# A change to a kernel

A Trainium2 kernel in raw Bass. Each change is traced through the code before it is run; then its result is given, and at the end why.

## The inputs

From the reference program:

~~~python
D_MODEL = 1024
BATCH = 1
SEQ = 256
DEPTH = 1
HG_HEADS = 4
HG_KDIM = 128
HG_VDIM = 128
HG_F = HG_HEADS * HG_KDIM
HG_V = HG_HEADS * HG_VDIM
HG_CHUNK = 64
MLA_HEADS = 8
MLA_NOPE = 64
MLA_ROPE = 32
MLA_VDIM = 64
MLA_QK = MLA_NOPE + MLA_ROPE
MLA_Q_RANK = 256
MLA_KV_RANK = 128
ATTN_BLOCK = 128
ROPE_THETA = 10000.0
N_GROUPS = 8
EXPERTS_PER_GROUP = 8
N_EXPERTS = N_GROUPS * EXPERTS_PER_GROUP
TOP_K = 2
D_EXPERT = 256
MOE_BLOCK = 128
PLE_DIM = 256
EPS = 1e-6
IN_WIDTHS = (HG_F, HG_F, HG_F, HG_V, HG_V, MLA_Q_RANK, MLA_KV_RANK, MLA_ROPE, D_MODEL, D_MODEL)
D_IN = HG_F * 3 + HG_V * 2 + MLA_Q_RANK + MLA_KV_RANK + MLA_ROPE + 2 * D_MODEL
GRID_W = 64
CTX_LEN = 256
CONV_W = 1024
CONV_K = 3
N_HEADS = 16
HEAD_DIM = 64
ATTN_W = N_HEADS * HEAD_DIM
WIN_ROWS_MAX = 8
WIN_COLS = 16
ROPE_BASE = 10000.0
N_BRANCH = 2
IN_SIZES = [CONV_W] * 4 + [ATTN_W] * 4 + [D_MODEL] * N_BRANCH
IN_COLS = sum(IN_SIZES)
K_OFF = 4 * CONV_W + ATTN_W
V_END = 4 * CONV_W + 3 * ATTN_W
def setup_inputs(seed=0):
    out = dict(first_inputs(seed))
    for name, value in second_inputs(seed + 1).items():
        if name != "x":
            out[name + "_2"] = value
    return out
def setup_inputs(seed=0):
    import zlib
    import numpy as np
    out = dict(_drawn_inputs(seed))
    spreads = {}
    factors = {'mla_qa_norm': 3.095,
     'mla_kva_norm': 3.132,
     'q_norm': 4.651,
     'k_norm': 4.314,
     'b_rg': 13.382,
     'b_re': 24.449,
     'conv_b_2': 8.0,
     'rpb_2': 31.596,
     'hg_lb': 3.985,
     'ln_ple': 4.85,
     'b_mod_2': 3.412,
     'post_g_2': 3.894}
    for name, (base, spread) in spreads.items():
        noise = np.random.default_rng([zlib.crc32(name.encode()), seed]).standard_normal(out[name].shape)
        drawn = base * np.exp(spread * noise) if base else spread * noise
        out[name] = __import__('jax').numpy.asarray(drawn.astype(out[name].dtype))
    for name, factor in factors.items():
        out[name] = (out[name] * factor).astype(out[name].dtype)
    return out
~~~

## The kernel

This version passes the check below. Parts that the changes do not touch are left out, as marked.

~~~python
from contextlib import ExitStack
import numpy as np
import concourse.bass as bass
from concourse import mybir
F32 = mybir.dt.float32
I32 = mybir.dt.int32
U8 = mybir.dt.uint8
ALU = mybir.AluOpType
ACT = mybir.ActivationFunctionType
AX_X = mybir.AxisListType.X
P = 128
T = 256
TT = T // P
D = 1024
DK = D // P
EPS = 1e-6
GH, GK = 4, 128
F_FLOOR = float(np.exp(-20.0))
MH, NOPE, ROPE, VD = 8, 64, 32, 64
QK = NOPE + ROPE
QR, KVR = 256, 128
NG, EPG = 8, 8
FE = 256
SLOT = 64
ROUNDS = (T - NG) // SLOT + NG
COL_Q, COL_FF, COL_FB, COL_V, COL_OG = 0, 512, 1024, 1536, 2048
COL_CQ, COL_CKV, COL_GA, COL_GB = 2560, 2816, 2976, 4000
H2, HD = 16, 64
# ... lines 29 to 31 left out
LEVELS = [128, 64, 32, 16, 8, "base_fwd", "base_bwd", "diag"]
# ... lines 33 to 35 left out
for _name, _n in (("pre_g_2", 8), ("b_mod_2", 16), ("conv_w_2", 24), ("conv_b_2", 8), ("c_2", 8), ("c_ctx_2", 8),
                  ("ln_mix", 8), ("ln_ple", 8), ("mla_qa_norm", 2), ("mla_kva_norm", 1), ("hg_lb", 16)):
    VEC_ROWS[_name] = (_at, _n)
# ... lines 39 to 45 stand in the diff
NCONST = _at
def constants():
    c = np.zeros((P, NCONST), np.float32)
    def put(name, value):
        a, n = CONST_COLS[name]
        c[:, a:a + n] = value
    i = np.arange(P)
# ... lines 53 to 65 stand in the diff
    d = np.arange(P) % HD
# ... lines 67 to 73 stand in the diff
    inside = (kc[None, :] >= start[:, None]) & (kc[None, :] < start[:, None] + WIN)
    put("winmask", np.where(inside, 0.0, -1e30))
    put("invfreq", 10000.0 ** (-np.arange(16, dtype=np.float32) / np.float32(16)))
    put("iota_slot", np.arange(P) % SLOT)
# ... lines 78 to 90 left out
def build(nc, a, out):
    with ExitStack() as ctx:
        sems = {}
        def S(name):
            if name not in sems:
                sems[name] = ctx.enter_context(nc.semaphore(name))
            return sems[name]
        def sb(name, shape, dt=F32):
            return ctx.enter_context(nc.sbuf_tensor(name, shape, dt))
        ring = sb("ring", [P, RING, 2048])
        X = sb("X", [P, TT, D])
        HN = sb("HN", [P, TT, D])
        HT = sb("HT", [P, DK, T])
# ... lines 104 to 112 left out
        PG = sb("PG", [P, D])
        POSI = sb("POSI", [P, TT], I32)
        SM = sb("SM", [P, 1200])
        RT = sb("RT", [P, 16], I32)
# ... lines 117 to 138 left out
        def const(name):
            at, n = CONST_COLS[name]
            return CST[:, at:at + n]
        def vec(name, k=0, n=1):
            at = VEC_ROWS[name][0] + k
            return VEC[:, at:at + n]
        def over(ap, *shape):
            return ap.to_broadcast([P] + list(shape))
        ident = const("ident")
# ... lines 148 to 152 left out
        GATE = area(7168, 16, T)
# ... lines 154 to 161 left out
        QKM = area(M0 + 3648, 2, TT, MH * QK)
# ... lines 163 to 173 left out
        OTG = area(M0 + 2048, GH, T)
        OTM = area(M0 + 3072, GH, T)
# ... lines 176 to 179 left out
        PTR = area(5632, 2, T)
# ... lines 181 to 195 left out
        PLT = area(10240, DK, T)
        E0 = 3072
        GA = area(E0 + 12304, DK, T)
# ... lines 199 to 207 left out
        RAW = area(E0 + 16400, 2, 512)
# ... lines 209 to 215 left out
        YF = area(E0 + 10256, TT, D)
        MODT = small(16, 2)
        CC = small(DK, 32)
        CSG = small(DK, 2)
        ACOL = small(2, DK)
# ... lines 221 to 231 left out
        MX, NMX, SUM, RSM = small(2, 2), small(2, 2), small(2, 2), small(2, 2)
        NMX2, SUM2, RSM2 = small(4), small(4), small(4)
        GMX, GEXP, GSM, PGR = small(2), small(TT, 8), small(2), small(2)
        VAL, VMX, GOH = small(TT, 8), small(2), small(TT, 8)
        EL, EL2, M1, M2, O1, O2 = small(TT, 8), small(TT, 8), small(2), small(2), small(TT, 8), small(TT, 8)
        DLT, E2W, DEN, W1, W2 = small(2), small(2), small(2), small(2), small(2)
        WT = small(TT, 8)
# ... lines 239 to 243 left out
        B = [ctx.enter_context(nc.psum_tensor(f"bank{i}", [P, 512], F32)) for i in range(8)]
        def wcols(w, c0, n, k=DK):
# ... lines 246 to 249 left out
        def fill(src, name, feature=True, ncols=256):
# ... lines 251 to 279 left out
        NRA = len(results)
# ... lines 281 to 299 left out
        of = {}
# ... lines 301 to 307 left out
        emptied, _n = {}, {"dve": 0, "act": 0}
        for i, r in enumerate(results):
            e = EMPTIER[r[0]]
            _n[e] += 1
            emptied[i] = (e, _n[e])
        def ready_sem(i):
            return ("res_a", i + 1) if i < NRA else ("res_c", i - NRA + 1)
        def wait_result(eng, i):
# ... lines 316 to 321 stand in the diff
            return max((j for j in range(i) if bank_no[j] == bank_no[i]), default=None)
        PAIRS = EPG // 2
# ... lines 324 to 360 left out
        def slot_view(f):
            _, k, n = fills[f]
            return ring[:, slot_of(f), 0:k * n].rearrange("p (k n) -> p k n", k=k)
        EARLY, SMALL = 16 * 12, 16 * 11
        NORMS = ["x", "lat", "ctx", "qk", "o", "hm", "ple", "two", "y"]
        NORMED = [n for n in NORMS if n not in ("ple", "y")]
        TURNS = ["x", "ctx", "hm", "ple", "two"]
        def nth(tag, seq=NORMS):
            return seq.index(tag) + 1
        block = ctx.enter_context(nc.Block())
        @block.sync
        def _(sp):
# ... lines 373 to 381 left out
            def expert_dma(j, g, extra=False):
                kind, e, half = moe_order[j]
                dst = expert_slot(j, extra)
                arrived = S("arr_extra") if extra else S(f"arr_m{moe_slot(j)}")
                if kind == "down":
                    src = a["w2"][0, bass.ds(g * EPG + e, 1), :, :].rearrange("o (c p) n -> p (o c) n", p=P)
                    sp.dma_start(dst.rearrange("p (c n) -> p c n", c=2), src).then_inc(arrived, 16)
                else:
                    name = ("w1", "w3")[half]
                    src = a[name][0, bass.ds(g * EPG + e, 1), :, :].rearrange("o (p k) n -> p (o k) n", p=P)
# ... lines 392 to 416 left out
            rounds = sp.value_load(RT[0:1, 0:1], min_val=4, max_val=ROUNDS)
# ... lines 418 to 423 left out
            for f in range(NA, NA + NC_):
# ... lines 425 to 428 left out
                sp.dma_start(slot_view(f), fills[f][0]).then_inc(S(f"arr_a{slot_of(f)}"), 16)
            for t in range(TT):
                for half in range(2):
                    sp.wait_ge(S("final"), 2 * t + half + 1)
                    c = slice(512 * half, 512 * half + 512)
                    sp.dma_start(out[0, t * P:t * P + P, c], HN[:, t, c]).then_inc(S("stored"), 16)
# ... lines 435 to 438 left out
        def _(pe):
            def wait_bank(i):
# ... lines 441 to 469 stand in the diff
                        mm.then_inc(S("turned"), 1)
            def cols(tile):
                return lambda k, t: tile[:, t, k * P:k * P + P]
            pe.wait_ge(S("early_in"), EARLY)
            pe.wait_ge(S("early_in"), EARLY)
            pe.transpose(B[0][:, 0:NVEC], VROW[0:NVEC, :], ident[0:NVEC, 0:NVEC]).then_inc(S("vec_ps"), 1)
            pe.wait_ge(S("normed"), nth("x", NORMED))
# ... lines 477 to 524 left out
            def gate_product(n=1):
                for _ in range(n):
                    i, part = gate_halves.pop(0)
# ... lines 528 to 580 left out
            for n, lv in enumerate(LEVELS):
# ... lines 582 to 586 left out
                if n >= 3:
                    pe.wait_ge(S("gla_a"), n - 2)
                for st in range(TT):
                    bank = B[GLA_BANKS[n % 3] + st]
                    for h in range(GH):
                        tt = 1 - st if lv == 128 else st
                        q = QT if lv == "diag" else DEC[n % 2][0].rearrange("p (h t) -> p h t", h=GH)
# ... lines 594 to 600 stand in the diff
                if j >= 2:
                    pe.wait_ge(S("cT"), 2 * j - 2)
                for k in (2 * j, 2 * j + 1):
# ... lines 604 to 611 stand in the diff
                        mm = pe.matmul(B[tt][:, h * P:h * P + P], sc, V[:, st, h * P:h * P + P],
                                       start=(st == 0), stop=(st == TT - 1))
            mm.then_inc(S("gla_o_ps"), 1)
            for c in range(GH):
                for t in range(TT):
                    mm = pe.transpose(B[4 + c // 2][:, (c % 2) * T + t * P:(c % 2) * T + t * P + P],
                                      OM[:, t, c * P:c * P + P], ident)
# ... lines 619 to 627 stand in the diff
                    mm = pe.transpose(B[4 + c // 2][:, (c % 2) * T + t * P:(c % 2) * T + t * P + P],
# ... lines 629 to 643 stand in the diff
            for t in range(TT):
# ... lines 645 to 655 left out
            U, ONE = const("ustrict"), const("ones")[:, 0:P]
            pe.matmul(B[5][:, 0:8], U, GOH[:, 0, :], start=True, stop=True)
            pe.matmul(B[5][:, 8:16], ONE, GOH[:, 0, :], start=True, stop=False)
            pe.matmul(B[5][:, 8:16], U, GOH[:, 1, :], start=False, stop=True)
# ... lines 660 to 666 stand in the diff
                if r is FIRST:
# ... lines 668 to 671 left out
                else:
# ... lines 673 to 679 stand in the diff
                        mm = pe.matmul(B[0][:, k * SLOT:k * SLOT + SLOT], HN[:, t, k * P:k * P + P], SEL[:, t, 0:SLOT],
                                       start=(t == 0), stop=(t == TT - 1))
                mm.then_inc(S("gath_ps"), 1)
            def moe_round(r, first=False):
                def at(n, k):
                    return r * n + k
                def up(p):
                    bank = B[3 + p % 2]
                    if p >= 2:
                        pe.wait_ge(S("hid"), at(PAIRS, p - 1))
# ... lines 690 to 723 left out
                def down(p):
                    pe.wait_ge(S("hht"), at(PAIRS, p + 1))
                    for e in range(2):
# ... lines 727 to 729 left out
                        for c in range(2):
                            for half in range(2):
                                mm = pe.matmul(B[5][half * SLOT:half * SLOT + SLOT, :],
                                               HHT[:, p % 2, c, e * SLOT:e * SLOT + SLOT], w[:, c, half * 512:half * 512 + 512],
                                               start=(p == 0 and e == 0 and c == 0),
                                               stop=(p == PAIRS - 1 and e == 1 and c == 1))
                        mm.then_inc(S("moe_used"), 1)
# ... lines 737 to 746 stand in the diff
                for p in range(PAIRS):
                    if p + 2 == PAIRS:
                        pe.wait_ge(S("sel"), at(1, 2))
# ... lines 750 to 756 left out
                pe.wait_ge(S("yy"), at(1, 1))
                pe.wait_ge(S("gath"), at(1, 2))
                for t in range(TT):
                    for half in range(2):
                        rows = slice(half * SLOT, half * SLOT + SLOT)
# ... lines 762 to 772 stand in the diff
            pe.wait_ge(S("ctx_done"), len(CTX))
            pe.wait_ge(S("table"), 1)
# ... lines 775 to 807 stand in the diff
            def scores2(u):
# ... lines 809 to 829 left out
            for u in range(H2):
                if u + 1 < H2:
                    scores2(u + 1)
                if u % 2 == 0:
                    i, part = conv_out[u // 2]
# ... lines 835 to 837 left out
                for n in (2 * u, 2 * u + 1):
# ... lines 839 to 841 left out
                    for kt in range(4):
# ... lines 843 to 857 stand in the diff
        @block.scalar
        def _(act):
            def sumsq(src, tag):
# ... lines 861 to 863 left out
            def turned(tag, done, gain, dst=HT):
                for k in range(4, 8):
                    if k % 2 == 0:
                        act.wait_ge(S("turned"), 4 * nth(tag, TURNS) - 3 + k // 2)
                    nc.scalar.activation(dst[:, k, :], B[4 + k // 2][:, (k % 2) * T:(k % 2) * T + T], ACT.Copy,
                                         scale=gain(k)).then_inc(S(done), 1)
            for name, (row, n) in VEC_ROWS.items():
                v = a[name]
                if name == "b_mod_2":
                    src = v[0, 0:2048].rearrange("(r p) -> r p", p=P)
                elif name == "conv_w_2":
                    src = v[0].rearrange("k (r p) -> (k r) p", p=P)
                elif name == "hg_lb":
                    src = v.rearrange("d j (r p) -> (d j r) p", p=P)
                elif name == "c_ctx_2":
                    src = v.rearrange("(r p) -> r p", p=P)
                else:
                    src = v[0].rearrange("(r p) -> r p", p=P)
# ... lines 882 to 958 left out
            scale = QK ** -0.5
            def context_turned(j):
                act.wait_ge(S("turned"), 4 * nth("ctx", TURNS) - 3 + j)
                for k in (2 * j, 2 * j + 1):
                    nc.scalar.activation(HT[:, k, :], B[6 + j % 2][:, (k % 2) * T:(k % 2) * T + T], ACT.Identity,
                                         scale=ACOL[:, 1, k:k + 1], bias=MODT[:, k, 1:2]).then_inc(S("cT"), 1)
# ... lines 965 to 969 left out
            def mla_exp(h):
# ... lines 971 to 973 left out
                for t in range(TT):
                    nc.scalar.activation(PR[:, h % 2, t, :], B[4 + h % 2][:, t * T:t * T + T], ACT.Exp, scale=scale,
                                         bias=NMX[:, h % 2, t:t + 1], accum_out=SUM[:, h % 2, t:t + 1])\
# ... lines 977 to 1002 left out
            for n in range(2, len(LEVELS) - 1):
                gla_exp(n)
                if n in (3, 4, 6):
                    gate_copy({3: 5, 4: 6, 6: 7}[n], ACT.Copy)
            act.wait_ge(S("emptied_act"), emptied[of["gate"][-1]][1])
# ... lines 1008 to 1015 stand in the diff
            act.wait_ge(S("acol"), 1)
            context_turned(0)
# ... lines 1018 to 1025 stand in the diff
            act.dma_start(PRAW[:], a["p"][0, 0].rearrange("(t p) d -> p t d", p=P)).then_inc(S("p_in"), 16)
            act.wait_ge(S("emptied_dve"), emptied[of["out"][-1]][1])
            sumsq(X, "hm")
# ... lines 1029 to 1031 left out
            nc.scalar.activation(PTR.rearrange("p a t -> p (a t)"), B[6][:, :], ACT.Copy).then_inc(S("pT"), 1)
            def embedding(n):
                i = of["pp"][n]
                wait_result(act, i)
                nc.scalar.activation(PP[:, :, 256 * n:256 * n + 256], bank_of(i)[:, :].rearrange("p (t c) -> p t c", t=TT),
                                     ACT.Copy).then_inc(S("emptied_act"), 1)
# ... lines 1038 to 1046 left out
            def moe_round(r):
                def at(n, k):
                    return r * n + k
# ... lines 1050 to 1063 left out
                act.wait_ge(S("moe_used"), at(NM, NM))
                nc.scalar.activation(YY, B[5][:, :], ACT.Copy).then_inc(S("yy"), 1)
                if isinstance(r, int) and (r, 3) in CTX_AT:
                    context(CTX_AT[(r, 3)], B[6])
            def context(n, bank):
                act.wait_ge(S("ctx_ps"), n + 1)
                _, kind, c = CTX[n]
                (context_keys if kind == "kc" else context_values)(c, bank).then_inc(S("ctx_done"), 1)
            for r in range(3):
                moe_round(r)
            act.wait_ge(S("table"), 1)
# ... lines 1075 to 1081 stand in the diff
                act.wait_ge(S("ple_x"), n + 1)
                for t in range(TT):
                    ins = nc.scalar.activation(HN[:, t, 256 * n:256 * n + 256], X[:, t, 256 * n:256 * n + 256], ACT.Square,
                                               accum_out=SS2[:, t, n:n + 1])
                return ins
            act.wait_ge(S("sumsq"), nth("ple"))
            for n, i in enumerate(of["ple"]):
# ... lines 1089 to 1091 left out
                if n == 0:
                    act.wait_ge(S("rms"), nth("ple"))
                for t in range(TT):
                    ins = nc.scalar.activation(SG[:, n % 2, t, :], bank_of(i)[:, t * 256:t * 256 + 256], ACT.Sigmoid,
                                               scale=rs["ple"][:, t:t + 1])
                ins.then_inc(S("emptied_act"), 1)
                if n >= 1:
                    square_two(n - 1)
            square_two(3).then_inc(S("sumsq"), 1)
# ... lines 1101 to 1106 stand in the diff
                                     ACT.Sigmoid).then_inc(S("sig2"), 1)
            for name, dst in (("ga", GA), ("gb", GB)):
                for n, i in enumerate(of[name]):
                    wait_result(act, i)
                    nc.scalar.activation(dst[:, 2 * n:2 * n + 2, :].rearrange("p a t -> p (a t)"), bank_of(i)[:, :],
                                         ACT.Sigmoid).then_inc(S("emptied_act"), 1)
# ... lines 1113 to 1135 left out
            def turned_weights(n):
# ... lines 1137 to 1141 left out
                nc.scalar.activation(turned2(c, e)[:, :, t * P:t * P + P],
                                     B[6 + n % 2][:, :].rearrange("p (k q) -> p k q", k=4), ACT.Copy).then_inc(S("na_pt"), 1)
            exp2(0)
            exp2(1)
            for n in range(H2 * TT):
                if n + 2 < H2 * TT:
                    exp2(n + 2)
# ... lines 1149 to 1155 stand in the diff
        M_TMP_Q = area(M0 + 6720, 4, TT, MH * 16)
        def norm_rope(ve, link, s, tmp):
            x = QKM[:, s].rearrange("p t (h d) -> p (t h) d", h=MH)
            link(ve.tensor_tensor(x, x, over(RSH[:, 16 * s:16 * s + 16].unsqueeze(2), 16, QK), ALU.mult))
# ... lines 1160 to 1172 left out
        def _(pool):
# ... lines 1174 to 1181 left out
            for t in range(TT):
                dst = QKM[:, 1, t].rearrange("p (h d) -> p h d", h=MH)
# ... lines 1184 to 1202 left out
            for n, lv in enumerate(LEVELS[:-1]):
# ... lines 1204 to 1208 left out
                if isinstance(lv, int):
# ... lines 1210 to 1217 left out
                    ks = halves(dk)
# ... lines 1219 to 1263 left out
        def _(dve):
            V_ = nc.vector
            links = [0]
            def link(ins):
                links[0] += 1
                ins.then_inc(S("dve_chain"), 1)
                dve.wait_ge(S("dve_chain"), links[0])
# ... lines 1271 to 1282 left out
            def turned(tag, done, gain, ks=range(4), bias=None, first_bank=4, dst=HT):
                for k in ks:
                    if k % 2 == 0:
                        dve.wait_ge(S("turned"), 4 * nth(tag, TURNS) - 3 + k // 2)
                    src = B[first_bank + k // 2][:, (k % 2) * T:(k % 2) * T + T]
                    if bias is None:
                        V_.tensor_scalar(dst[:, k, :], src, gain(k), None, ALU.mult).then_inc(S(done), 1)
                    else:
                        V_.tensor_scalar(HT[:, k, :], src, gain(k), bias(k), ALU.mult, ALU.add).then_inc(S(done), 1)
# ... lines 1292 to 1308 left out
            V_.tensor_copy(CQ[:, :, :], tiles(i)).then_inc(S("emptied_dve"), 1)
            i = of["ckv"][0]
            wait_result(dve, i)
            V_.tensor_copy(CK[:, :, :], tiles(i)[:, :, 0:160]).then_inc(S("emptied_dve"), 1)
# ... lines 1313 to 1334 left out
                V_.tensor_copy(QKM[:, 0, :, 256 * n:256 * n + 256], tiles(i)).then_inc(S("emptied_dve"), 1)
# ... lines 1336 to 1354 left out
            V_.tensor_scalar(KQ, KQ, -1.0, float(np.pi / 2), ALU.mult, ALU.add).then_inc(S("ang"), 1)
# ... lines 1356 to 1398 left out
            scale = QK ** -0.5
# ... lines 1400 to 1409 left out
                V_.tensor_tensor_scan(FC[:, h, :], const("ones"), SF[:, h, :], 0.0, ALU.mult, ALU.add).then_inc(S("fsum"), 1)
                dve.wait_ge(S("fsum"), h + 1)
                V_.memset(BX[:, h, 0:1], 0.0)
                return V_.tensor_tensor_scan(BX[:, h, 1:T], const("ones")[:, 0:T - 1], SF[:, GH + h, 0:T - 1], 0.0,
                                             ALU.mult, ALU.add)
            def gla_operands(n):
                lv = LEVELS[n]
# ... lines 1417 to 1434 left out
            def gla_scores(n):
                lv = LEVELS[n]
                dve.wait_ge(S("gla_s"), n + 1)
# ... lines 1438 to 1443 stand in the diff
                    elif lv == 64:
# ... lines 1445 to 1451 stand in the diff
            for h in range(MH):
                if h + 1 < MH:
# ... lines 1454 to 1461 left out
                V_.tensor_tensor(OM[:, :, h * VD:h * VD + VD], B[h % 2][:, 0:TT * VD].rearrange("p (t v) -> p t v", t=TT),
                                 over(RSM[:, h % 2, :].unsqueeze(2), TT, VD), ALU.mult).then_inc(S("mla_o"), 1)
# ... lines 1464 to 1489 left out
                V_.tensor_tensor(pair(8, n), pair(8, n), bank_of(i)[:, :], ALU.mult).then_inc(S("emptied_dve"), 1)
# ... lines 1491 to 1493 left out
                V_.tensor_tensor(pair(0, n), pair(0, n), bank_of(i)[:, :], ALU.mult).then_inc(S("emptied_dve"), 1)
                dve.wait_ge(S("emptied_dve"), emptied[i][1])
                V_.tensor_tensor(pair(0, n), pair(0, n), pair(8, n), ALU.add).then_inc(S("merged"), 1)
            for n, i in enumerate(of["out"]):
                wait_result(dve, i)
                xs = X[:, :, 256 * n:256 * n + 256]
                V_.tensor_tensor(xs, xs, tiles(i), ALU.add).then_inc(S("emptied_dve"), 1)
# ... lines 1501 to 1519 left out
            V_.tensor_tensor(GEXP, g, over(GMX.unsqueeze(2), TT, 8), ALU.subtract).then_inc(S("gdiff"), 1)
            dve.wait_ge(S("group"), 1)
            for t in range(TT):
                link(V_.tensor_tensor(GEX, LGT[:, t, 8:72].rearrange("p (g e) -> p g e", g=NG),
                                      over(GOH[:, t, :].unsqueeze(2), NG, EPG), ALU.mult))
                link(V_.tensor_reduce(EL[:, t, :], GEX.rearrange("p g e -> p e g"), AX_X, ALU.add))
            link(first_max(EL, M1, O1))
# ... lines 1527 to 1543 stand in the diff
            link(V_.tensor_scalar(NR, CNT, 0.5, None, ALU.is_gt))
            for lot in range(1, T // SLOT):
                link(V_.scalar_tensor_tensor(out=NR, in0=CNT, scalar=SLOT * lot + 0.5, in1=NR, op0=ALU.is_gt, op1=ALU.add))
            link(V_.tensor_scalar(NR[:, 0:1], NR[:, 0:1], 1.0, None, ALU.max))
            link(V_.tensor_tensor_scan(ENDS, const("ones")[:, 0:8], NR, 0.0, ALU.mult, ALU.add))
# ... lines 1549 to 1568 left out
            def moe_round(r):
                def at(n, k):
                    return r * n + k
# ... lines 1572 to 1579 left out
                for p in range(PAIRS):
                    bank = B[3 + p % 2]
                    dve.wait_ge(S("moe_sig"), at(PAIRS, p + 1))
                    V_.tensor_tensor(SGM[:, p % 2], SGM[:, p % 2], bank[:, 0:FE], ALU.mult).then_inc(S("moe_silu"), 1)
                    if p == PAIRS - 1:
                        dve.wait_ge(S("gath_ps"), at(1, 2))
                        gathered()
                    dve.wait_ge(S("moe_silu"), at(PAIRS, p + 1))
                    V_.scalar_tensor_tensor(out=HHR[:, p % 2], in0=bank[:, FE:2 * FE], scalar=WPR[:, p:p + 1],
                                            in1=SGM[:, p % 2], op0=ALU.mult, op1=ALU.mult).then_inc(S("hid"), 1)
                    if p == 0:
                        dve.wait_ge(S("str"), at(1, 1))
# ... lines 1592 to 1604 stand in the diff
                moe_round(r)
            rounds = dve.value_load(RT[0:1, 0:1], min_val=4, max_val=ROUNDS)
            with dve.Fori(3, rounds) as r:
# ... lines 1608 to 1610 left out
            for n, i in enumerate(of["ple"]):
                dve.wait_ge(S("emptied_act"), emptied[i][1])
                link(V_.tensor_tensor(SG[:, n % 2], SG[:, n % 2], PP[:, :, 256 * n:256 * n + 256], ALU.mult))
                xs = X[:, :, 256 * n:256 * n + 256]
                V_.tensor_tensor(xs, xs, SG[:, n % 2], ALU.add).then_inc(S("ple_x"), 1)
# ... lines 1616 to 1622 stand in the diff
            V_.memset(UC[:, :, T + 1:T + 2], 0.0)
            def two(tile, n):
# ... lines 1625 to 1627 left out
            for n, i in enumerate(of["b"]):
                wait_result(dve, i)
                dve.wait_ge(S("emptied_dve"), emptied[of["za"][n]][1])
                V_.tensor_tensor(two(YA, n), two(YA, n), bank_of(i)[:, :], ALU.mult).then_inc(S("emptied_dve"), 1)
            for n, i in enumerate(of["xin"]):
                wait_result(dve, i)
                dve.wait_ge(S("emptied_act"), emptied[of["c"][n]][1])
# ... lines 1635 to 1637 left out
            dve.wait_ge(S("emptied_dve"), emptied[of["xin"][-1]][1])
# ... lines 1639 to 1646 left out
            for m in range(8):
                conv_chunk(m).then_inc(S("conv"), 1)
# ... lines 1649 to 1658 stand in the diff
                if m >= 4:
                    V_.tensor_tensor(dst, dst, RTM[:, m % 2, :], ALU.add).then_inc(S("roped"), 1)
                else:
                    link(V_.tensor_tensor(dst, dst, RTM[:, m % 2, :], ALU.add))
                    V_.tensor_scalar(dst, dst, s, None, ALU.mult).then_inc(S("roped"), 1)
            def conv_gate(n):
                i = of["yconv"][n]
                wait_result(dve, i)
                V_.tensor_tensor(two(GA, n), two(GA, n), bank_of(i)[:, :], ALU.mult).then_inc(S("emptied_dve"), 1)
# ... lines 1668 to 1681 left out
                V_.tensor_tensor(HT[:, c, :], B[0][:, 0:T], ZB[:, c, :], ALU.mult).then_inc(S("na_o"), 1)
# ... lines 1683 to 1698 left out
            for n, i in enumerate(of["yattn"]):
                wait_result(dve, i)
                V_.tensor_tensor(two(GB, n), two(GB, n), bank_of(i)[:, :], ALU.mult).then_inc(S("emptied_dve"), 1)
# ... lines 1702 to 1708 stand in the diff
                dve.wait_ge(S("y_sq"), 4 * t + 4)
                link(V_.tensor_reduce(ss["y"][:, t:t + 1], SSY[:, t, :], AX_X, ALU.add))
                V_.tensor_scalar(ss["y"][:, t:t + 1], ss["y"][:, t:t + 1], 1.0 / D, EPS, ALU.mult, ALU.add)\
                  .then_inc(S("y_ms"), 1)
            def out_final(t, half):
                dve.wait_ge(S("y_gain"), 4 * t + 2 * half + 2)
                dve.wait_ge(S("y_rms"), t + 1)
# ... lines 1716 to 1732 stand in the diff
          "w_in_2", "conv_w_2", "conv_b_2", "w_out_conv_2", "w_out_attn_2", "w_o_2"]
# ... lines 1734 to 1754 left out
~~~

## The check

Each version is built for the chip and then run in the instruction-level simulator with its race detector on. The run must end, and the outputs must be finite and agree with the reference within bounds. A version can fail by a data race, a semaphore race, a deadlock, NaN or inf, wrong values, a read of memory that it has not written, or a refusal by the build. The simulator fills memory that was never written with NaN and refuses most reads of bytes that still belong to an earlier tile.

## Change 1, to the kernel above

~~~diff
--- before.py
+++ after.py
@@ -39,7 +39,7 @@
     _at += _n
 NVEC = _at
 CONST_COLS, _at = {}, 0
-for _name, _n in (("ident", 128), ("ustrict", 128), ("ones", 256), ("rot", 128), ("cosT", 256), ("sinT", 256),
+for _name, _n in (("ident", 128), ("ustrict", 128), ("ones", 256), ("cosT", 256), ("sinT", 256),
                   ("winmask", 256), ("invfreq", 16), ("iota_slot", 128), ("rev8", 8), ("pick2", 2), ("row0", 128), ("round_id", ROUNDS)):
     CONST_COLS[_name] = (_at, _n)
     _at += _n
@@ -53,13 +53,6 @@
     put("ident", np.eye(P))
     put("ustrict", i[:, None] < i[None, :])
     put("ones", 1.0)
-    rot = np.zeros((P, P))
-    for r in range(P):
-        if (r % 32) < 16:
-            rot[r + 16, r] = -1.0
-        else:
-            rot[r - 16, r] = 1.0
-    put("rot", rot)
     half = HD // 2
     inv = 10000.0 ** (-np.arange(0, half, 2, dtype=np.float32) / np.float32(half))
     t = np.arange(T)
@@ -67,7 +60,7 @@
     where = np.where(d[:, None] < 32, (t // GW)[None, :], (t % GW)[None, :]).astype(np.float32)
     ang = where * inv.astype(np.float32)[d % 16][:, None]
     put("cosT", np.cos(ang.astype(np.float64)))
-    put("sinT", np.sin(ang.astype(np.float64)))
+    put("sinT", np.sin(ang.astype(np.float64)) * np.where(i % 32 < 16, -1.0, 1.0)[:, None])
     qc = i % GW
     start = np.clip(qc - WIN // 2, 0, GW - WIN)
     kc = np.arange(T) % GW
@@ -316,6 +309,8 @@
             n, v = ready_sem(i)
             eng.wait_ge(S(n), v)
         bank_no = [2 + n % 2 if r[0] == "gate" else 1 if r[0] == "yconv" else n % 4 for n, r in enumerate(results)]
+        for i, n in zip(of["pp"], (0, 1, 3, 2)):
+            bank_no[i] = n
         def bank_of(i):
             return B[bank_no[i]]
         def bank_before(i):
@@ -441,29 +436,40 @@
                 if bank_before(i) is not None:
                     e, n = emptied[bank_before(i)]
                     pe.wait_ge(S("emptied_" + e), n)
-            def product(i, act, first=None, parts=(0, 1)):
+            def wait_emptied(i):
+                pe.wait_ge(S("emptied_" + emptied[i][0]), emptied[i][1])
+            def product(i, act, first=None, parts=(0, 1), ks=None, ahead=None):
                 name, f, c0, feature, n = results[i]
-                if first is None and 0 in parts:
+                begins = 0 in parts and (ks is None or 0 in ks)
+                if first is None and begins:
                     wait_bank(i)
-                if c0 == 0 and 0 in parts:
+                if c0 == 0 and begins:
                     wait_slot(pe, f)
                 w, bank = slot_view(f), bank_of(i)
                 k_n = fills[f][1]
                 for part in parts:
-                    for k in range(k_n):
+                    for k in ks or range(k_n):
+                        if ahead is not None and part == parts[0]:
+                            ahead(k)
                         if feature:
                             mm = pe.matmul(bank[:, part * T:part * T + T], w[:, k, c0 + part * P:c0 + part * P + P],
                                            act[:, k, :], start=(k == 0), stop=(k == k_n - 1))
                         else:
                             mm = pe.matmul(bank[:, part * 256:part * 256 + n], act[:, k, part * P:part * P + P],
                                            w[:, k, c0:c0 + n], start=(k == 0), stop=(k == k_n - 1))
-                if 1 in parts:
+                if 1 in parts and (ks is None or k_n - 1 in ks):
                     mm.then_inc(S(ready_sem(i)[0]), 1)
-            def products(name, act):
+            def products(name, act, ahead=None):
                 for i in of[name]:
-                    product(i, act)
-            def turn_rows(src, first_bank=4):
+                    product(i, act, ahead=ahead if i == of[name][0] else None)
+            def pairs_of(sem, base=0):
+                return lambda k: pe.wait_ge(S(sem), base + k // 2 + 1) if k % 2 == 0 else None
+            def two_engines(first, second):
+                return lambda k: pe.wait_ge(S(first if k < 4 else second), k % 4 + 1)
+            def turn_rows(src, first_bank=4, halfway=None):
                 for k in range(DK):
+                    if halfway is not None and k == DK // 2:
+                        halfway()
                     for t in range(TT):
                         mm = pe.transpose(B[first_bank + k // 2][:, (k % 2) * T + t * P:(k % 2) * T + t * P + P], src(k, t), ident)
                     if k % 2 == 1:
@@ -594,7 +600,8 @@
                         k = DEC[n % 2][1].rearrange("p (h t) -> p h t", h=GH)
                         mm = pe.matmul(bank[:, h * P:h * P + P], k[:, h, st * P:st * P + P],
                                        q[:, h, tt * P:tt * P + P], start=True, stop=True)
-                mm.then_inc(S("gla_s"), 1)
+                    if st == TT - 1 or lv == "diag":
+                        mm.then_inc(S("gla_s"), 1)
             def turn_context(j, bank):
                 if j == 0:
                     pe.wait_ge(S("normed"), nth("ctx", NORMED))
@@ -604,8 +611,8 @@
                     for t in range(TT):
                         mm = pe.transpose(bank[:, (k % 2) * T + t * P:(k % 2) * T + t * P + P], HN[:, t, k * P:k * P + P], ident)
                 mm.then_inc(S("turned"), 1)
-            pe.wait_ge(S("gla_a"), len(LEVELS))
             for tt in range(TT):
+                pe.wait_ge(S("gla_a"), len(LEVELS) + tt)
                 for h in range(GH):
                     for st in range(TT):
                         sc = AD[:, st, h, :] if st == tt else AXX[:, st, h, :]
@@ -619,9 +626,8 @@
             mm.then_inc(S("omT_ps"), 1)
             turn_context(0, B[6])
             turn_context(1, B[7])
-            pe.wait_ge(S("omT"), 1)
             pe.wait_ge(S("gla_o"), 1)
-            products("yb", OTM)
+            products("yb", OTM, ahead=pairs_of("omT"))
             pe.wait_ge(S("normed"), nth("o", NORMED))
             for c in range(GH):
                 for t in range(TT):
@@ -629,15 +635,14 @@
                                       OO[:, t, c, :], ident)
             mm.then_inc(S("ogT_ps"), 1)
             turn_context(2, B[6])
-            pe.wait_ge(S("ogT"), 1)
-            products("ya", OTG)
+            products("ya", OTG, ahead=pairs_of("ogT"))
             turn_context(3, B[7])
-            pe.wait_ge(S("merged"), 4)
-            products("out", GATE[:, 0:8, :])
+            products("out", GATE[:, 0:8, :], ahead=pairs_of("merged"))
+            pe.wait_ge(S("cT"), 8)
+            product(of["kc"][0], HT, parts=(0,), ks=range(2))
             pe.wait_ge(S("emptied_dve"), emptied[of["out"][-1]][1])
-            pe.wait_ge(S("cT"), 8)
             turn_rows(lambda k, t: X[:, t, :].rearrange("p (q k) -> p k q", k=DK)[:, k, :])
-            product(of["kc"][0], HT, parts=(0,))
+            product(of["kc"][0], HT, parts=(0,), ks=range(2, DK))
             pe.wait_ge(S("rT_dve"), 4)
             pe.wait_ge(S("rT_act"), 4)
             pe.wait_ge(S("small_in"), SMALL)
@@ -660,7 +665,8 @@
             pe.matmul(B[5][:, 16:24], ONE, GOH[:, 0, :], start=True, stop=False)
             pe.matmul(B[5][:, 16:24], ONE, GOH[:, 1, :], start=False, stop=True).then_inc(S("rank_ps"), 1)
             pe.wait_ge(S("pT"), 1)
-            products("pp", PTR)
+            for i in of["pp"][:-1]:
+                product(i, PTR)
             FIRST = 0
             def slot_in(j, r):
                 n = moe_slot(j)
@@ -673,7 +679,7 @@
                     pe.wait_ge(S(f"arr_m{n}"), r * slot_sum[n] + (slot_after[j] - missing.get(n, 0)))
             def expert_weights(j, r, k):
                 return expert_slot(j, r is FIRST and j in EXTRA).rearrange("p (k n) -> p k n", k=k)
-            SCATTER = (0, 1, 2, 5)
+            SCATTER = (0, 1, 5, 2)
             def gather():
                 for k in range(DK):
                     for t in range(TT):
@@ -737,10 +743,14 @@
                 pe.wait_ge(S("gath"), at(1, 1))
                 up(0)
                 if not first:
-                    pe.wait_ge(S("moe_x"), r)
+                    pe.wait_ge(S("moe_x"), 2 * r + 1)
+                if first:
+                    wait_emptied(of["pp"][3])
                 for t in range(TT):
                     mm = pe.transpose(B[2][:, t * P:t * P + P], SEL[:, t, :], ident)
                 mm.then_inc(S("str_ps"), 1)
+                if first:
+                    pe.wait_ge(S("moe_x"), 1)
                 for t in range(TT):
                     mm = pe.matmul(B[1][:, 0:EPG], SEL[:, t, :], WT[:, t, :], start=(t == 0), stop=(t == TT - 1))
                 mm.then_inc(S("sel_ps"), 1)
@@ -762,11 +772,12 @@
                         mm = pe.matmul(B[SCATTER[2 * t + half]][:, :], STR[rows, t * P:t * P + P], YY[rows, :],
                                        start=True, stop=True)
                 mm.then_inc(S("scat_ps"), 1)
-            for i in range(NRA - 4, NRA):
-                pe.wait_ge(S("emptied_" + emptied[i][0]), emptied[i][1])
             pe.wait_ge(S("normed"), nth("hm", NORMED))
             pe.wait_ge(S("sel"), 1)
+            wait_emptied(of["pp"][0])
             gather()
+            product(of["pp"][-1], PTR)
+            wait_emptied(of["pp"][2])
             moe_round(FIRST, first=True)
             for r in (1, 2):
                 moe_round(r)
@@ -775,33 +786,19 @@
             rounds = pe.value_load(RT[0:1, 0:1], min_val=4, max_val=ROUNDS)
             with pe.Fori(3, rounds) as r:
                 moe_round(r)
-            pe.wait_ge(S("moe_x"), rounds + 0)
-            turn_rows(cols(X))
-            pe.wait_ge(S("pleT_dve"), 4)
-            pe.wait_ge(S("pleT_act"), 4)
+            pe.wait_ge(S("moe_x"), rounds * 2)
+            turn_rows(cols(X), halfway=lambda: pe.wait_ge(S("moe_x"), rounds * 2 + 1))
             for i in of["ple"]:
-                product(i, PLT, first=True)
+                product(i, PLT, first=True, ahead=two_engines("pleT_dve", "pleT_act") if i == of["ple"][0] else None)
             products("vc", HT)
             pe.wait_ge(S("normed"), nth("two", NORMED))
             turn_rows(cols(HN))
-            pe.wait_ge(S("twoT"), 8)
-            for name in ("zb", "ga", "gb", "za", "b", "c", "xin"):
+            products("zb", HT, ahead=two_engines("twoT", "twoT_act"))
+            for name in ("ga", "gb", "za", "b", "c", "xin"):
                 products(name, HT)
-            def rotate(m):
-                i = (of["q2"] + of["k2"])[m]
-                pe.wait_ge(S("emptied_act"), emptied[i][1])
-                if m >= 2:
-                    pe.wait_ge(S("roped"), m - 1)
-                pe.matmul(B[4 + m % 2][:, :], const("rot"), RAW[:, m % 2, :], start=True, stop=True)\
-                  .then_inc(S("rot_ps"), 1)
-            for m, i in enumerate(of["q2"] + of["k2"]):
-                product(i, HT)
-                if m:
-                    rotate(m - 1)
-            product(of["v2"][0], HT)
-            rotate(7)
-            for i in of["v2"][1:]:
-                product(i, HT)
+            products("q2", HT)
+            products("k2", HT)
+            products("v2", HT)
             pe.wait_ge(S("roped"), 8)
             for i in of["v2"]:
                 pe.wait_ge(S("emptied_" + emptied[i][0]), emptied[i][1])
@@ -843,15 +840,15 @@
                         mm = pe.transpose(B[6 + n % 2][:, kt * P:kt * P + P], PR2[:, n % 4, kt * P:kt * P + P], ident)
                     mm.then_inc(S("na_pT"), 1)
             values2(H2 // 2 - 1)
-            pe.wait_ge(S("na_o"), H2 // 2)
-            products("yattn", HT)
-            pe.wait_ge(S("merged2"), 4)
+            products("yattn", HT, ahead=lambda k: pe.wait_ge(S("na_o"), k + 1))
             for t in range(TT):
                 for n, i in enumerate(of["wo"]):
                     _, f, _, _, _ = results[i]
                     if t == 0:
                         wait_slot(pe, f)
                     for k in range(DK):
+                        if t == n == 0:
+                            pairs_of("merged2")(k)
                         mm = pe.matmul(B[4 * t + n][:, 0:256], GA[:, k, t * P:t * P + P], slot_view(f)[:, k, :],
                                        start=(k == 0), stop=(k == DK - 1))
                     mm.then_inc(S("wo_ps"), 1)
@@ -1008,8 +1005,8 @@
             nc.scalar.activation(GATE[:, 2:8, :], GATE[:, 2:8, :], ACT.Sigmoid).then_inc(S("gate_sig"), 1)
             act.wait_ge(S("omT_ps"), 1)
             for c in range(2):
-                ins = nc.scalar.activation(OTM[:, 2 * c:2 * c + 2, :].rearrange("p a t -> p (a t)"), B[4 + c][:, :], ACT.Copy)
-            ins.then_inc(S("omT"), 1)
+                nc.scalar.activation(OTM[:, 2 * c:2 * c + 2, :].rearrange("p a t -> p (a t)"), B[4 + c][:, :], ACT.Copy)\
+                  .then_inc(S("omT"), 1)
             act.wait_ge(S("gla_o"), 1)
             nc.scalar.activation(OSQ, OO.rearrange("p t h v -> p (t h) v"), ACT.Square).then_inc(S("sumsq"), 1)
             act.wait_ge(S("mod_in"), 1)
@@ -1018,8 +1015,8 @@
             context_turned(1)
             act.wait_ge(S("ogT_ps"), 1)
             for c in range(2):
-                ins = nc.scalar.activation(OTG[:, 2 * c:2 * c + 2, :].rearrange("p a t -> p (a t)"), B[4 + c][:, :], ACT.Copy)
-            ins.then_inc(S("ogT"), 1)
+                nc.scalar.activation(OTG[:, 2 * c:2 * c + 2, :].rearrange("p a t -> p (a t)"), B[4 + c][:, :], ACT.Copy)\
+                  .then_inc(S("ogT"), 1)
             context_turned(2)
             context_turned(3)
             act.wait_ge(S("normed"), nth("o", NORMED))
@@ -1075,7 +1072,7 @@
             rounds = act.value_load(RT[0:1, 0:1], min_val=4, max_val=ROUNDS)
             with act.Fori(3, rounds) as r:
                 moe_round(r)
-            act.wait_ge(S("moe_x"), rounds + 0)
+            act.wait_ge(S("moe_x"), rounds * 2 + 1)
             sumsq(X, "ple")
             turned("ple", "pleT_act", lambda k: vec("ln_ple", k), PLT)
             def square_two(n):
@@ -1101,6 +1098,11 @@
             for n, i in enumerate(of["vc"]):
                 wait_result(act, i)
                 context_values(2 + n, bank_of(i)).then_inc(S("emptied_act"), 1)
+            for k in range(4, 8):
+                if k % 2 == 0:
+                    act.wait_ge(S("turned"), 4 * nth("two", TURNS) - 3 + k // 2)
+                nc.scalar.activation(HT[:, k, :], B[4 + k // 2][:, (k % 2) * T:(k % 2) * T + T], ACT.Identity,
+                                     scale=ACOL[:, 0, k:k + 1], bias=MODT[:, k, 0:1]).then_inc(S("twoT_act"), 1)
             for n, i in enumerate(of["zb"]):
                 wait_result(act, i)
                 nc.scalar.activation(ZB[:, 2 * n:2 * n + 2, :].rearrange("p a t -> p (a t)"), bank_of(i)[:, :],
@@ -1149,7 +1151,7 @@
                 turned_weights(n)
             for t in range(TT):
                 for n in range(4):
-                    act.wait_ge(S("y_gain"), 4 * t + n + 1)
+                    act.wait_ge(S("wo_ps"), 4 * t + n + 1)
                     nc.scalar.activation(HN[:, t, 256 * n:256 * n + 256], B[4 * t + n][:, 0:256], ACT.Square,
                                          accum_out=SSY[:, t, n:n + 1]).then_inc(S("y_sq"), 1)
         M_TMP_K = area(M0, 4, TT, MH * 16)
@@ -1438,6 +1440,8 @@
                 if n:
                     dve.wait_ge(S("gla_a"), n)
                 for st in range(TT):
+                    if lv == "diag" and st:
+                        dve.wait_ge(S("gla_s"), n + 2)
                     bank = B[GLA_BANKS[n % 3] + st][:, :].rearrange("p (h t) -> p h t", h=GH)
                     if lv == 128:
                         ins = V_.tensor_copy(AXX[:, st], bank)
@@ -1445,7 +1449,8 @@
                         ins = V_.tensor_copy(AD[:, st], bank)
                     else:
                         ins = V_.copy_predicated(AD[:, st], over(MSK[:, MASK_OF[lv]:MASK_OF[lv] + 1, :], GH, P), bank)
-                ins.then_inc(S("gla_a"), 1)
+                    if st == TT - 1 or lv == "diag":
+                        ins.then_inc(S("gla_a"), 1)
             dve.wait_ge(S("logf"), 1)
             dve.wait_ge(S("qk_pool"), 1)
             mla_max(0)
@@ -1527,17 +1532,6 @@
             link(V_.scalar_tensor_tensor(out=EL2, in0=O1, scalar=-1e30, in1=EL, op0=ALU.mult, op1=ALU.add))
             link(first_max(EL2, M2, O2))
             V_.tensor_tensor(DLT, M2, M1, ALU.subtract).then_inc(S("ediff"), 1)
-            dve.wait_ge(S("gexp"), 1)
-            link(V_.tensor_reduce(GSM, GEXP, AX_X, ALU.add))
-            link(V_.reciprocal(PGR, GSM))
-            dve.wait_ge(S("eexp"), 1)
-            link(V_.tensor_scalar(DEN, E2W, 1.0, None, ALU.add))
-            link(V_.reciprocal(W1, DEN))
-            link(V_.tensor_tensor(W1, W1, PGR, ALU.mult))
-            link(V_.tensor_tensor(W2, W1, E2W, ALU.mult))
-            link(V_.tensor_tensor(O1, O1, over(W1.unsqueeze(2), TT, 8), ALU.mult))
-            link(V_.tensor_tensor(O2, O2, over(W2.unsqueeze(2), TT, 8), ALU.mult))
-            V_.tensor_tensor(WT, O1, O2, ALU.add)
             dve.wait_ge(S("rank_ps"), 1)
             V_.tensor_copy(RK, B[5][:, 0:16].rearrange("p (t g) -> p t g", t=TT))
             link(V_.tensor_copy(CNT, B[5][:, 16:24]))
@@ -1592,13 +1586,24 @@
                         dve.wait_ge(S("pos_next"), at(1, 1))
                         select()
                 dve.wait_ge(S("scat_ps"), at(1, 1))
-                for t in range(TT):
-                    for half in range(2):
+                for half in range(2):
+                    for t in range(TT):
                         xs = X[:, t, half * 512:half * 512 + 512]
-                        ins = V_.tensor_tensor(xs, xs, B[(0, 1, 2, 5)[2 * t + half]][:, :], ALU.add)
-                ins.then_inc(S("moe_x"), 1)
-                dve.wait_ge(S("moe_x"), at(1, 1))
+                        ins = V_.tensor_tensor(xs, xs, B[(0, 1, 5, 2)[2 * t + half]][:, :], ALU.add)
+                    ins.then_inc(S("moe_x"), 1)
+                dve.wait_ge(S("moe_x"), at(2, 3))
             select()
+            dve.wait_ge(S("gexp"), 1)
+            link(V_.tensor_reduce(GSM, GEXP, AX_X, ALU.add))
+            link(V_.reciprocal(PGR, GSM))
+            dve.wait_ge(S("eexp"), 1)
+            link(V_.tensor_scalar(DEN, E2W, 1.0, None, ALU.add))
+            link(V_.reciprocal(W1, DEN))
+            link(V_.tensor_tensor(W1, W1, PGR, ALU.mult))
+            link(V_.tensor_tensor(W2, W1, E2W, ALU.mult))
+            link(V_.tensor_tensor(O1, O1, over(W1.unsqueeze(2), TT, 8), ALU.mult))
+            link(V_.tensor_tensor(O2, O2, over(W2.unsqueeze(2), TT, 8), ALU.mult))
+            V_.tensor_tensor(WT, O1, O2, ALU.add).then_inc(S("moe_x"), 1)
             dve.wait_ge(S("gath_ps"), 1)
             gathered()
             for r in range(3):
@@ -1616,7 +1621,7 @@
             dve.wait_ge(S("sumsq"), nth("two"))
             link(V_.tensor_reduce(ss["two"], SS2, AX_X, ALU.add))
             normalize(X, "two")
-            turned("two", "twoT", lambda k: ACOL[:, 0, k:k + 1], range(DK), lambda k: MODT[:, k, 0:1])
+            turned("two", "twoT", lambda k: ACOL[:, 0, k:k + 1], bias=lambda k: MODT[:, k, 0:1])
             for n, i in enumerate(of["zb"]):
                 silu_result(ZB[:, 2 * n:2 * n + 2, :].rearrange("p a t -> p (a t)"), i, "sig2", n + 1)
             V_.memset(UC[:, :, 0:1], 0.0)
@@ -1649,10 +1654,10 @@
                 s = 1.0 if m >= 4 else HD ** -0.5
                 dst = two(QT2 if m < 4 else KT2, m % 4)
                 i = (of["q2"] + of["k2"])[m]
-                dve.wait_ge(S("rot_ps"), m + 1)
+                dve.wait_ge(S("emptied_act"), emptied[i][1])
                 d3 = dst.rearrange("p (a t) -> p a t", a=2)
-                V_.tensor_tensor(d3, B[4 + m % 2][:, :].rearrange("p (a t) -> p a t", a=2),
-                                 over(const("sinT").unsqueeze(1), 2, T), ALU.mult)
+                link(V_.stream_shuffle(dst, RAW[:, m % 2, :], [(lane + 16) % 32 for lane in range(32)]))
+                V_.tensor_tensor(d3, d3, over(const("sinT").unsqueeze(1), 2, T), ALU.mult)
                 raw = RAW[:, m % 2, :].rearrange("p (a t) -> p a t", a=2)
                 link(V_.tensor_tensor(RTM[:, m % 2, :].rearrange("p (a t) -> p a t", a=2), raw,
                                       over(const("cosT").unsqueeze(1), 2, T), ALU.mult))
@@ -1702,7 +1707,7 @@
                 dve.wait_ge(S("emptied_dve"), emptied[i][1])
                 V_.tensor_tensor(two(GA, n), two(GA, n), two(GB, n), ALU.add).then_inc(S("merged2"), 1)
             def out_gain(t, n):
-                dve.wait_ge(S("wo_ps"), 4 * t + n + 1)
+                dve.wait_ge(S("y_sq"), 4 * t + n + 1)
                 V_.tensor_tensor(YF[:, t, 256 * n:256 * n + 256], B[4 * t + n][:, 0:256], PG[:, 256 * n:256 * n + 256],
                                  ALU.mult).then_inc(S("y_gain"), 1)
             def out_norm(t):
@@ -1716,17 +1721,13 @@
                 c = slice(512 * half, 512 * half + 512)
                 V_.scalar_tensor_tensor(out=HN[:, t, c], in0=YF[:, t, c], scalar=rs["y"][:, t:t + 1], in1=X[:, t, c],
                                         op0=ALU.mult, op1=ALU.add).then_inc(S("final"), 1)
-            for n in range(4):
-                out_gain(0, n)
-            out_norm(0)
-            out_gain(1, 0)
-            for half in range(2):
-                out_final(0, half)
-            for n in range(1, 4):
-                out_gain(1, n)
-            out_norm(1)
-            for half in range(2):
-                out_final(1, half)
+            for t in range(TT):
+                for n in range(3):
+                    out_gain(t, n)
+                out_norm(t)
+                out_gain(t, 3)
+                for half in range(2):
+                    out_final(t, half)
 _NAMES = ["x", "p", "positions", "ln_mix", "w_in", "hg_lb", "hg_onorm", "w_oA", "mla_qa_norm", "mla_kva_norm", "w_uq",
           "w_ukv", "q_norm", "k_norm", "w_oB", "w_out", "ln_moe", "w_rg", "b_rg", "w_re", "b_re", "w1", "w3", "w2",
           "ln_ple", "w_ple_gate", "w_ple_proj", "c_2", "ctx_2", "c_ctx_2", "w_mod_2", "b_mod_2", "pre_g_2", "post_g_2",
~~~

### Trace

1. Hunks in order.
 - Constants: "rot" is dropped; sinT gains a sign.
 - `bank_no` for pp becomes 0, 1, 3, 2.
 - `product` gains `ks` and `ahead`.
 - Diag level: gla_s and gla_a are incremented once per st.
 - yb, ya, out take per-pair waits (omT, ogT, merged); kc[0] is split in k.
 - pp[3] goes after the gather; SCATTER becomes (0, 1, 5, 2); moe_x counts 2 per round plus 1 for WT.
 - PLE turn has a halfway wait; "two" is turned by both engines (twoT, twoT_act).
 - Rotation moves from PE to a `stream_shuffle`.
 - yattn waits on na_o per k; wo waits on merged2 per pair.
 - ACT squares wo before DVE gains it. The WT block moves behind the first `select()`.

2. Rotation. The old matrix gave out[r] = -raw[r+16] for r%32 < 16, else raw[r-16]. The shuffle takes lane (r+16)%32, and the sign now sits in sinT, negative for i%32 < 16. Rows 0, 15, 16 and 31 agree. `link` orders the shuffle before the in-place multiply; the linked cosT operation follows the multiply before the final add. RAW is read after emptied_act. ACT's guard on reusing RAW is left out. Values close.

3. GLA. LEVELS has 8 entries, so n = 7 raises gla_s to 8 and 9. DVE waits 8 for st 0 and n+2 = 9 for st 1, and raises gla_a to 8 and 9. PE waits 8+tt, and tt = 0 reads AD[:, 0] and AXX[:, 1], the latter written at n = 0. tt = 1 reads AD[:, 1] at 9. Target banks are B[tt], so even if the diag level used banks 0 and 1, each is drained at its own count. Closed.

4. yb, ya, out. The first result waits omT 1 at k=0 and 2 at k=2, against two ACT increments of two chunks each. merged rises once per two chunks to 4. These products call `wait_bank`, and the `gla_o` wait that stays ahead of yb covers the GLA output in B[tt]. kc[0] with ks (0, 1), then 2 to 7: start only at k=0, and between them the turns write banks 4 to 7. The accumulation survives.

5. Does the late pp[3] form a cycle with ACT's embedding(3)? PE's gather needs normed, sel and emptied pp[0]. DVE reaches `select()` before its gexp and eexp waits, so those exponentials need not precede sel. ACT's exact order is left out. The new waits drain bank 0 (pp[0]), bank 3 (pp[2]) and bank 2 (pp[3]); bank 1 is covered because emptied_act is cumulative. No cycle is visible.

6. moe_x. WT gives 1 and each round adds 2. Round 1 on PE waits 3, round 2 waits 5, DVE ends round r at 2r+3. After the rounds, PE waits 2·rounds: the first half of the last round. That half drains banks 0 and 5 and completes X columns 0 to 511, while the turns k = 0 to 3 write banks 4 and 5 and read those columns. The halfway wait brings 2·rounds+1. The two SCATTER lists match. Closed.

7. "two". DVE turns k 0 to 3, ACT 4 to 7 after turned 19 and 20; `two_engines` waits 1 to 4 on each. The vc products read HT ahead of these turns on PE, so its old contents are no longer needed. Closed on the counts.

8. yattn. The old code waited na_o 8 before any product. The new one waits `k + 1` at each k of part 0. DVE evacuates every head pair from one bank: `V_.tensor_tensor(HT[:, c, :], B[0][:, 0:T], ...)`, c = 0 to 7. Right after values2(7), the k=0 matmul needs only na_o 1. Is yattn[0] in bank 0? If it is, that matmul overwrites B[0] while DVE may still have c=7 to read. `wait_bank` covers only the previous listed result in the bank, not the attention output. If it is in bank 1, 2 or 3, bank 0 comes only after part 0 of yattn[0] has waited na_o 8, and that overlap closes. The list is partly left out, so the next step takes both cases.

9. wo. The loop writes `B[4 * t + n]` and calls no `wait_bank`. For t = n = 0 it writes B[0], and the k=0 wait is `merged2` 1, where formerly it was 4. DVE, per n: multiplies `two(GB, n)` by `bank_of(i)`, waits its own emptied count, adds into GA, raises merged2. So merged2 = 1 proves only yattn[0]'s bank drained. yattn has four consecutive results with bank n % 4 and no override, so exactly one of them sits in bank 0. If it is yattn[j] with j ≥ 1, PE's k=0 matmul into B[0] is unordered with DVE's read of yattn[j] from B[0]. Waits at k=2, 4, 6 come after that first write.

10. The two cases cover everything: j = 0 meets step 8's overlap, j ≥ 1 meets step 9's. Which is likely? The pp override (0, 1, 3, 2) fits pp beginning at a multiple of 4. With four ple and two vc results (context_values starts at 2+n) and groups of four after them, yattn takes banks 2, 3, 0, 1, so j = 2. Then wo's first matmul may start after merged2 1, while DVE still owes the read of yattn[2] in B[0]. The wo slot arrival wait does not mention DVE's drain. The Trainium skill's PSUM page says engines touching the same bank and quadrant must be kept apart by semaphore and that the chip does not arbitrate.

11. Tail. ACT waits wo_ps, DVE waits y_sq, so each bank is read by one engine at a time. y_gain reaches 4t+4 before out_final's second half, and y_rms follows y_sq 4t+4, so HN scratch is finished before the final write. Closed.

12. Weighing. Shuffle, moe counts, GLA split and tail hold on the printed lines. The shortened wait at merged2, or the one at na_o if yattn[0] is in bank 0, also dropped the bank guard for B[0], and with four consecutive results in bank n % 4 no start of yattn avoids both overlaps. No deadlock is expected earlier. The forecast is an unordered PE write against a DVE read in PSUM bank 0, most likely at the first wo product, reported by the race detector before values are compared.

Verdict before the run: it fails with a data race (chance of passing: 6 in 100).

### Result

The version failed with a data race.

~~~text
PsumBankConflict: PSUM bank conflict (core 0): PE WRITE(bank0) and the earlier DVE READ(bank0) both use PSUM bank 0, partitions 0-31, and nothing orders them: the earlier instruction is DVE instruction #638 and engine PE is only synchronized with DVE instructions through #635.
Prior Instruction I-6103 : DVE TensorTensor wait:S[res_c]>=53 out=[dt.float32@AR_set+6144:[[25152, 128], [1, 512]]] in=[dt.float32@AR_set+6144:[[25152, 128], [1, 512]], dt.float32@bank0_set:[[512, 128], [1, 512]]] op=AluOpType.mult  update:S[emptied_dve]++1
Current Instruction I-4012 :  PE Matmult wait:S[merged2]>=1 out=[dt.float32@bank0_set:[[512, 128], [1, 256]]] in=[dt.float32@ring_set+4096:[[16384, 128], [1, 256]], dt.float32@AR_set+15376:[[25152, 128], [1, 128]]] start_tensor_calc=True stop_tensor_calc=False tile_size=(128, 128) tile_position=(0, 0) 
~~~

## Why change 1 failed

Another version passed the same check. Against the failing version:

~~~diff
--- before.py
+++ after.py
@@ -311,6 +311,8 @@
         bank_no = [2 + n % 2 if r[0] == "gate" else 1 if r[0] == "yconv" else n % 4 for n, r in enumerate(results)]
         for i, n in zip(of["pp"], (0, 1, 3, 2)):
             bank_no[i] = n
+        for i, n in zip(of["yattn"], (2, 3, 1, 0)):
+            bank_no[i] = n
         def bank_of(i):
             return B[bank_no[i]]
         def bank_before(i):
@@ -849,7 +851,7 @@
                     for k in range(DK):
                         if t == n == 0:
                             pairs_of("merged2")(k)
-                        mm = pe.matmul(B[4 * t + n][:, 0:256], GA[:, k, t * P:t * P + P], slot_view(f)[:, k, :],
+                        mm = pe.matmul(B[4 - 4 * t + n][:, 0:256], GA[:, k, t * P:t * P + P], slot_view(f)[:, k, :],
                                        start=(k == 0), stop=(k == DK - 1))
                     mm.then_inc(S("wo_ps"), 1)
         @block.scalar
@@ -1152,7 +1154,7 @@
             for t in range(TT):
                 for n in range(4):
                     act.wait_ge(S("wo_ps"), 4 * t + n + 1)
-                    nc.scalar.activation(HN[:, t, 256 * n:256 * n + 256], B[4 * t + n][:, 0:256], ACT.Square,
+                    nc.scalar.activation(HN[:, t, 256 * n:256 * n + 256], B[4 - 4 * t + n][:, 0:256], ACT.Square,
                                          accum_out=SSY[:, t, n:n + 1]).then_inc(S("y_sq"), 1)
         M_TMP_K = area(M0, 4, TT, MH * 16)
         M_TMP_Q = area(M0 + 6720, 4, TT, MH * 16)
@@ -1708,7 +1710,7 @@
                 V_.tensor_tensor(two(GA, n), two(GA, n), two(GB, n), ALU.add).then_inc(S("merged2"), 1)
             def out_gain(t, n):
                 dve.wait_ge(S("y_sq"), 4 * t + n + 1)
-                V_.tensor_tensor(YF[:, t, 256 * n:256 * n + 256], B[4 * t + n][:, 0:256], PG[:, 256 * n:256 * n + 256],
+                V_.tensor_tensor(YF[:, t, 256 * n:256 * n + 256], B[4 - 4 * t + n][:, 0:256], PG[:, 256 * n:256 * n + 256],
                                  ALU.mult).then_inc(S("y_gain"), 1)
             def out_norm(t):
                 dve.wait_ge(S("y_sq"), 4 * t + 4)
~~~

The first `wo` product writes bank 0 after too small a count. Its loop calls no `wait_bank`, so the only guard on `B[4 * t + n]` at t = n = 0 was `pe.wait_ge(S("merged2"), 4)`, which the change replaced with `pairs_of("merged2")(k)`. At k = 0 this waits for 1.

DVE raises `merged2` once per n, after multiplying `two(GB, n)` by `bank_of(i)`. A count of 1 therefore proves only that `yattn[0]` is drained. The message shows a later `yattn` read of bank 0 under `S[res_c]>=53` as DVE #638, while PE is ordered only through #635. Two instructions per n, a multiply and an add, make #638 likely `yattn[2]`. Counts 2, 3 and 4 are awaited only at k = 2, 4 and 6, after that write.

The repair's `B[4 - 4 * t + n]` sends t = 0 to banks 4 to 7. Banks 0 to 3 follow at t = 1, after count 4. ACT's square and DVE's gain read the same new banks. That cures the ordering.

The deciding rule comes from the message and the PSUM page: a TensorE write and a VectorE read of one bank and quadrant must be ordered. The chip does not arbitrate; it raises an error and the read may return wrong data. A chip would be harmed if the two overlap in time, or if the write lands before the read (not run).

The trace in hindsight. The forecast was right. Step 9 decided it: with `merged2` at 1, PE writes B[0] while DVE still owes a later `yattn` read there; the message prints that same wait. Step 10 guessed j = 2 from left-out result lists; #635 and #638 fit it. The result settles step 8's doubt: `yattn[0]` was not in bank 0, since the conflicting read is a later one. Steps 5 and 8 also leaned on left-out lines. The passing version keeps the moe_x, GLA, shuffle and `na_o` edits, so their closings stand in the simulator.

To carry over. When one wait for a final count is split into per-chunk waits, check what else the full count guarded, here the PSUM bank that the next product overwrites without a `wait_bank`.
